# A change to a kernel

A Trainium2 kernel in raw Bass. Each change is traced through the code before it is run; then its result is given, and at the end why.

## The inputs

From the reference program:

~~~python
D_MODEL = 1024
BATCH = 1
SEQ = 512
DEPTH = 1
MEM_LEN = 256
A_HEADS = 8
A_HEAD_DIM = 64
A_WIDTH = A_HEADS * A_HEAD_DIM
MOBA_BLOCK = 256
MOBA_TOPK = 3
Q_BLOCK = 128
G_HEADS = 4
G_WIDTH = D_MODEL - A_WIDTH
G_HEAD_V = G_WIDTH // G_HEADS
G_KEY_WIDTH = G_WIDTH // 2
G_HEAD_K = G_KEY_WIDTH // G_HEADS
G_GATE_RANK = 16
G_GATE_NORM = 16.0
G_CHUNK = 64
MIX_WIDTH = A_WIDTH + G_WIDTH
IN_SPLITS = (A_WIDTH, A_WIDTH, A_WIDTH, G_KEY_WIDTH, G_KEY_WIDTH, G_WIDTH, G_GATE_RANK, G_WIDTH)
IN_COLS = 3 * A_WIDTH + 2 * G_KEY_WIDTH + G_WIDTH + G_GATE_RANK + G_WIDTH
X_HEADS = 4
X_HEAD_DIM = D_MODEL // X_HEADS
D_FF = 4 * D_MODEL
RP_BUCKETS = 32
RP_MAX_DIST = 128
EPS = 1e-6
GMLP_WIDTH = 512
GMLP_GROUPS = 4
GMLP_GROUP_DIM = GMLP_WIDTH // GMLP_GROUPS
CHUNK = 128
ATTN_PATTERNS = ((128, 1), (512, 4), (2048, 16))
N_ATTN_GROUPS = len(ATTN_PATTERNS)
HEADS_PER_GROUP = 4
HEAD_DIM = 128
ATTN_GROUP_WIDTH = HEADS_PER_GROUP * HEAD_DIM
ROPE_DIM = HEAD_DIM // 4
def setup_inputs(seed=0):
    out = dict(first_inputs(seed))
    for name, value in second_inputs(seed + 1).items():
        if name != "x":
            out[name + "_2"] = value
    return out
def setup_inputs(seed=0):
    import zlib
    import numpy as np
    out = dict(_drawn_inputs(seed))
    spreads = {}
    factors = {'norm_xattn': 8.0,
     'norm_mem': 6.001,
     'b_gate_2': 8.0,
     'ln_v_bias_2': 5.854,
     'norm_mlp': 3.855}
    for name, (base, spread) in spreads.items():
        noise = np.random.default_rng([zlib.crc32(name.encode()), seed]).standard_normal(out[name].shape)
        drawn = base * np.exp(spread * noise) if base else spread * noise
        out[name] = __import__('jax').numpy.asarray(drawn.astype(out[name].dtype))
    for name, factor in factors.items():
        out[name] = (out[name] * factor).astype(out[name].dtype)
    return out
~~~

## The kernel

This version passes the check below. Parts that the changes do not touch are left out, as marked.

~~~python
import math
from contextlib import ExitStack
from itertools import chain
import numpy as np
import concourse.bass as bass
from concourse import mybir
F32 = mybir.dt.float32
F32R = mybir.dt.float32r
I32 = mybir.dt.int32
ACT = mybir.ActivationFunctionType
ALU = mybir.AluOpType
AX = mybir.AxisListType
P = 128
T = 512
TT = T // P
D = 1024
KC = D // P
M = 256
# ... lines 19 to 25 left out
B_HEADS, B_DIM = 4, 128
PATTERNS = 3
RADIUS = 64
# ... lines 29 to 85 left out
        self.kind, self.banks, self.fill = kind, banks, fill
        self.n, self.h, self.p = n, h, p
        self.out, self.major, self.src, self.dst = out, major, src, dst
        self.rows, self.half, self.bank, self.blk, self.mid = rows, half, bank, blk, mid
        self.first, self.splits = first, splits
        self.ready, self.qk_ready, self.after = ready, qk_ready, after
# ... lines 92 to 97 left out
        self.part, self.sum_a, self.sq = part, sum_a, sq
# ... lines 99 to 104 left out
class Schedule:
# ... lines 106 to 112 left out
        self.mine, self.coming = [], [self.unit(("first", t)) for t in range(4)]
# ... lines 114 to 130 left out
    def add(self, kind, banks=(), counts=(), **more):
        fields = dict(more)
        for name, n in dict(counts).items():
            fields[name] = self.count(name, n)
        st = Step(kind, list(banks), [self.fill(b) for b in banks], **fields)
        (self.items if self.body is None else self.body).append(st)
        return st
# ... lines 138 to 150 left out
    def units_of(self, g):
        out, first = [], self.n_units
# ... lines 153 to 180 left out
        elif kind in UNITS:
# ... lines 182 to 185 left out
        self.before = (list(self.fills), dict(self.counts), self.group, self.n_units, self.n_raw, self.n_down)
# ... lines 187 to 218 left out
    def bank_steps(self, out, major, src, rows=KC, banks=4, halves=1, ready=None, blk=0, mid=None, dst=None, p=None,
# ... lines 220 to 222 left out
        self.mine = self.coming
# ... lines 224 to 228 left out
        free = [] if g == 0 else [(b, self.fills_of(b)) for b in ((3, 5) if pairs else (self.last_bank,))]
        for i in range(steps):
# ... lines 231 to 261 left out
            st = self.add("gemm", [bank], counts, out=out, major=major, src=src, rows=rows, half=half,
                          first=(b == 0), splits=splits, splits_lo=splits_lo, units=[self.placed(u) for u in self.mine],
# ... lines 264 to 272 left out
            elif fused or pairs:
                together.append(st)
                st.fused = together if together_at else None
                st.first = i < 2
# ... lines 277 to 290 left out
    def products(self, dst, first=False, last=False):
        g = self.group
        self.group += 1
        self.mine = self.coming
        self.coming = self.units_of(g + 1)
        if self.body is not None and self.group == self.before[2] + 4:
            for u, slot in zip(self.coming, self.again):
                u.slot = slot
        place = {u.slot: j for j, u in enumerate(self.mine)}
# ... lines 300 to 307 left out
        for j in range(7):
# ... lines 309 to 316 left out
            yield self.add("product", banks, n=j, dst=dst, first=first, last=last, splits=splits,
                           units=[self.placed(self.mine[j])], held=held, of=ends, sum_a=sums, sq=squared)
        self.last_bank = bank + 1
def at(count, turn, plus=0):
    value, growth = count
    if turn is None or growth == 0:
        return value + plus
    assert value + plus > 0
# ... lines 325 to 331 stand in the diff
WINDOW = 2 * P
BAND_PLACES = [(0, RADIUS, WINDOW - RADIUS), (1, 0, WINDOW), (2, 0, WINDOW), (3, 0, WINDOW - RADIUS)]
PAIRS = [(j, i) for i in range(TT) for j in range(i)]
def make_schedule():
# ... lines 336 to 341 left out
    def scale_rms(src, tt, at_):
        if at_ == "evac":
            at_ = ready()
        return s.add("scale_rms", src=src, n=tt, ready=at_)
    def scale_by(src, tt):
        st = s.add("scale", counts={"rstd": 1, "xn": 1}, src=src, n=tt)
        if tt == 0:
            s.scaled = st.xn
    def scale(src, tt, at_):
        scale_rms(src, tt, at_)
        scale_by(src, tt)
    def transposed(tiles, gains, dst, src, of=None):
        chunks = [4, 5, 6, 7, 0, 1, 2, 3] if src == "mix" else list(range(KC))
        st = s.add("turn", range(KC), {"hi": KC}, tiles=tiles, gains=gains, dst=dst, src=src, chunks=chunks,
                   ready=all_out() if src == "mix" else None, of=of)
# ... lines 357 to 369 left out
        st = s.add("moments", (), {"rstd": 1}, mode=mode, n=tt, yg=yg, mean=s.added["mix" if mode == "mix" else (mode, tt)])
# ... lines 371 to 374 left out
        st = s.add("apply", (), counts, mode=mode, n=tt, chunks=halves, rstd=[s.rstd_at[mode, tt], 0],
                   made=None if from_psum else [s.gained[mode, tt], 0], ready=s.gained[mode, tt] if from_psum else None)
# ... lines 377 to 381 left out
        st = s.add("again", (), {"rstd": 1, "sq_sum": 2}, n=tt, xrows=s.applied[tt], mean=s.added["again", tt])
        s.rstd_at["again", tt] = st.rstd[0]
    def gain(tt):
        st = s.add("gain", (), {"xn": 2}, n=tt, rstd=[s.rstd_at["again", tt], 0])
# ... lines 386 to 388 left out
        st = s.add("turn2", (b, b + 1), mode=mode, n=tt, xn=s.scaled_at[tt])
# ... lines 390 to 407 left out
    def filled_by(st):
        return [(b, f, 1) for b, f in zip(st.banks, st.fill)]
    def run_mlp(dst, after_last, last):
        def up(after=None):
            s.gemm("up", "T", "act", pairs=True, dst=dst, after=after)
        def down(first=False):
# ... lines 414 to 418 left out
        down(first=True)
# ... lines 420 to 427 left out
        for st in s.products(dst, last=True):
            pass
        after_last(filled_by(st))
        last(s.bank_steps("add", "tok", "act", rows=4, halves=2, dst=dst, by_tile=True, after=filled_by(st)))
# ... lines 432 to 476 left out
        st = s.add("mem_turn", banks, {"hi": len(chunks)}, chunks=chunks, xn=s.scaled)
# ... lines 478 to 491 left out
    for p in range(1, A_HEADS // 2):
# ... lines 493 to 505 left out
        else:
            go(steps, 1)
            first = s.items.pop()
# ... lines 509 to 520 left out
    st = s.add("og_turn", (4, 5, 6, 7), {"hi": 4})
# ... lines 522 to 528 left out
    def qk_split(h, evicted, earlier=None):
        s.add("qk_split", h=h, ready=evicted, of=earlier)
    def qk(banks, h, evicted=None):
        st = s.add("ca_qk", banks, {"smax": 1, "nmax": 1}, h=h, rstd=x_rstd)
# ... lines 533 to 555 left out
    xo = s.ahead(s.bank_steps("add", "tok", "mid", dst="x", blk=0, in_parts=True))
# ... lines 557 to 571 left out
    tile_by_tile(s.bank_steps("add", "tok", "mid", dst="x", blk=1), lambda tt: scale("x", tt, "evac"))
# ... lines 573 to 609 left out
    s.gemm("up", "T", "act", ready=act_ready, pairs=True)
    run_mlp("x", lambda taken: s.add("load2", ready=taken), first_end)
    go(s.project0, 16)
    for p in range(PATTERNS):
        s.gemm("v2", "tok", "act", p=p)
        v_ready, mine = ready(), roped[0]
# ... lines 616 to 618 left out
        qk = s.add("bt_qk", qk_banks(0), {"smax": 1}, h=0, p=p, roped=mine)
        for h in range(B_HEADS):
            go(steps, 1)
            t = s.add("bt_t", t_banks, h=h, p=p, ready=filled_by(qk))
            early = p > 0 and h + 1 < B_HEADS
            if early:
                qk = s.add("bt_qk", qk_banks(h + 1), {"smax": 1}, h=h + 1, p=p, roped=mine)
# ... lines 626 to 632 stand in the diff
        if p + 1 == PATTERNS:
            v_done, steps = ready(), s.bank_steps("u", "T", "act")
            go(steps, 1)
            s.add("bt_pv", (7,), h=h, p=p, ready=filled_by(t))
# ... lines 637 to 650 left out
    s.add("ybsplit", counts={"hi": 1}, ready=filled_by(ya))
    for n in range(2, 4):
        s.gemm("gate", "T", "act", blk=n)
    s.gemm("bra", "T", "mid", rows=4, halves=2, mid=0, ready=filled_by(ya))
# ... lines 655 to 659 left out
    first = list(s.bank_steps("mix", "tok", "act", ready=merged_ready, blk=0))
    guard("mix", ("sq_mix", first[-1].yg), (4, 8), EPS)
    steps, turned_at = s.bank_steps("mix", "tok", "act", blk=1), []
    for tt in range(TT):
        st = next(steps)
        s.gained["mix", tt] = filled_by(first[tt]) + filled_by(st)
# ... lines 666 to 701 left out
def two_blocks(nc, a, out):
    s = make_schedule()
    with ExitStack() as ctx:
        def sem(name):
            return ctx.enter_context(nc.semaphore(name))
        slab_bytes = 212800 + 8 * 1024
        base = -(-nc.sbuf_base // 64) * 64
        ctx.enter_context(nc.sbuf_tensor("slab", [P, slab_bytes], mybir.dt.uint8, align_bytes=64))
# ... lines 710 to 736 left out
        ident = const("ident", [P])
# ... lines 738 to 759 left out
        own = const("own", [P])
# ... lines 761 to 820 left out
        top_, low_ = slice(0, 2 * P), slice(2 * P, T)
# ... lines 822 to 828 left out
        n_band, n_own = TT * WINDOW, len(OWN) * P
        p_band = [slot(f"p_band{n}", 4, [n_band], n * 4 * n_band) for n in range(2)]
        p_own = [slot(f"p_own{n}", 4, [n_own], n * 4 * n_own) for n in range(2)]
        p_b = lambda st: (p_band if st.p == 0 else p_own)[st.h % 2]
        pt_band, pt_own = slot("pt_band", 4, [n_band], 8 * n_band), slot("pt_own", 4, [n_own], 8 * n_own)
        pt_b = lambda st: pt_band if st.p == 0 else pt_own
        v_b = slot("v_b", 3, [TT, 4 * P])
        u_b = [slot(f"u_b{p}", (0, 5, 1)[p], [B_HEADS, T]) for p in range(PATTERNS)]
# ... lines 837 to 845 left out
        psum = ctx.enter_context(nc.psum_tensor("banks", [P, 8, 512], F32))
        bias_dram = nc.dram_tensor("bias_dram", [A_HEADS, REL], F32).ap()
        skew_dram = nc.dram_tensor("skew_dram", [A_HEADS, P, REL], F32).ap()
        stat_dram = nc.dram_tensor("stat_dram", [PATTERNS, T, B_HEADS * 2], F32).ap()
        share_dram = nc.dram_tensor("share_dram", [PATTERNS, T * B_HEADS], F32).ap()
        bank_done = [sem(f"bank_done{b}") for b in range(8)]
        bank_free = [sem(f"bank_free{b}") for b in range(8)]
# ... lines 853 to 865 left out
        x_in = [sem(f"x_in{tt}") for tt in range(TT)]
        mem_in, cols_in, ident_in, const_in, glr_in, table_in = (
            sem(n) for n in ("mem_in", "cols_in", "ident_in", "const_in", "glr_in", "table_in"))
        glr_hi, glr_lo, gate_abs, gate_log, cum_made = (sem(n) for n in ("glr_hi", "glr_lo", "gate_abs", "gate_log", "cum_made"))
        pad_made, lev_diff, lev_exp, lev_made, far_exp, far_made, far_diff, own_clear = (
            sem(n) for n in ("pad_made", "lev_diff", "lev_exp", "lev_made", "far_exp", "far_made", "far_diff", "own_clear"))
        state_zero = sem("state_zero")
        sq_g, ss_g, rstd_g = sem("sq_g"), sem("ss_g"), sem("rstd_g")
        sig_made = sem("sig_made")
        max_x = sem("max_x")
        qk_hi, qk_lo = sem("qk_hi"), sem("qk_lo")
        smax, shares_made, row_scored = sem("smax"), sem("shares_made"), sem("row_scored")
        px_made = sem("px_made")
        bias_out, skew_out, near_in = sem("bias_out"), sem("skew_out"), sem("near_in")
# ... lines 880 to 900 left out
        def landed(kind, raw):
            if kind == "first":
# ... lines 903 to 948 left out
        def copies_of(st):
# ... lines 950 to 958 left out
                return va[:, b, :], full, 1.0, b != 1
            if st.out == "qa":
                return qa[:, b, :], full, A_DIM ** -0.5, b % 2 == 0
            if st.out == "ka":
                return ka[:, b, :], full, 1.0, b % 2 == 0
            if st.out == "qx":
                return qx[:, 4 * st.blk + b, :], full, X_DIM ** -0.5, b % 2 == 0
            if st.out == "v2":
                return v_b[:, b, :], full, 1.0, b % 2 == 0
            return None
        def blocks_of(p):
            return BAND if p == 0 else OWN
        block = ctx.enter_context(nc.Block())
        @block.sync
        def _(sp):
            for tt in range(TT):
                sp.dma_start(x[:, tt, :], a["x"][P * tt:P * tt + P, :]).then_inc(x_in[tt], 16)
                if tt == 1:
                    sp.dma_start(ident[:], a["ident"]).then_inc(ident_in, 16)
# ... lines 978 to 980 left out
            def load(kind, slot, tile, free, turn):
                wait(sp, lo_w, at(free, turn))
                t = at(tile, turn)
                src = a["weights"][t] if isinstance(t, int) else a["weights"][bass.ds(t, 1)].rearrange("o p w -> p (o w)")
                if kind == "raw":
                    sp.dma_start(w_raw[:, slot, :], src).then_inc(raw_in[slot], 16)
                else:
                    sp.dma_start(w_down[:, slot, :], src).then_inc(down_in[slot], 16)
# ... lines 989 to 1010 left out
            for tt in range(TT):
                for half in range(2):
                    cols_of = slice(512 * half, 512 * half + 512)
# ... lines 1014 to 1016 left out
        @block.tensor
        def _(pe):
# ... lines 1019 to 1028 left out
            def gemm(st, turn):
                if st.fused is None:
                    return
                if st.halved is not None:
# ... lines 1033 to 1038 left out
                for k in range(st.rows):
                    tile = k // 2 + st.half * (st.rows // 2)
                    if (st.first or st.fused) and k % 2 == 0:
                        pe.wait_ge(lo_w, at(st.units[tile][0], turn, 1))
                    if st.rows == 4 and st.out == "add" and st.first and st.half == 0 and k == 0:
                        pe.wait_ge(lo_a, at(st.part, turn))
                    if st.ready is not None:
# ... lines 1046 to 1054 left out
            def contract(st, k, tile, tokens=None):
                slot = st.units[tile][1]
                b, n = st.bank, st.nth
                if st.src == "mid":
                    m = k // 4 if st.mid is None else st.mid
                    act = (mid_hi[m][:, k % 4, :], mid_lo[m][:, k % 4, :])
                elif st.src == "memT":
# ... lines 1062 to 1064 left out
                w = [x_[:, slot, (k % 2) * 512:(k % 2) * 512 + 512] for x_ in (w_hi, w_lo)]
                start, stop = k == 0, k == st.rows - 1
                if st.major == "T":
                    lhs, wide = [x_[:, n * P:n * P + P] for x_ in w], M if st.src == "memT" else T
                    if tokens is not None:
                        return product(psum[:, b, tokens], lhs, [x_[:, tokens] for x_ in act], start, stop)
# ... lines 1071 to 1076 stand in the diff
            def part_of(steps, h, ready, turn):
                pe.wait_ge(lo_w, at(steps[0].units[h][0], turn, 1))
                wait_ready(pe, ready, turn)
                for st in steps:
# ... lines 1081 to 1086 left out
            def half_of(steps, side, ready, turn):
                tokens = slice(2 * P * side, 2 * P * side + 2 * P)
# ... lines 1089 to 1100 left out
            def handle(st, turn):
# ... lines 1102 to 1104 left out
                elif k == "part":
                    part_of(st.of, st.n, st.ready, turn)
                elif k == "half":
                    first, end = st.banks_of
                    half_of(st.of[first:end], 0, st.ready, turn)
                elif k == "turn2":
                    src = h_tok if st.mode == "final" else y
                    for g, b in enumerate(st.banks):
# ... lines 1113 to 1115 left out
                        for c in range(4):
                            mm = pe.transpose(psum[:, b, c * P:c * P + P], src[:, st.n, (4 * g + c) * P:(4 * g + c + 1) * P], ident[:])
# ... lines 1118 to 1129 left out
                elif k == "turn":
                    in_turn = lambda tt: (0, 1, 2, 4, 5, 6, 7, 3) if tt == 0 else range(KC)
                    for n, tt in [(n, tt) for tt in range(st.tiles) for n in in_turn(tt)]:
# ... lines 1133 to 1139 left out
                        if n == 0 and st.of in (None, "opening"):
                            pe.wait_ge(xn_made, at(st.src, turn, tt + 1))
# ... lines 1142 to 1227 left out
                elif k == "mem_turn":
                    pe.wait_ge(xn_made, at(st.xn, turn, MT))
                    for n, c in enumerate(st.chunks):
# ... lines 1231 to 1233 left out
                        for tt in range(MT):
                            mm = pe.transpose(psum[:, b, n % 2 * M + tt * P:n % 2 * M + tt * P + P], memn[:, tt, c * P:c * P + P], ident[:])
                        if n % 2 == 1:
                            mm.then_inc(bank_done[b], 1)
                elif k == "og_turn":
                    for c, b in enumerate(st.banks):
                        begin(b, st.fill[c], turn)
                        for tt in range(TT):
                            mm = pe.transpose(psum[:, b, tt * P:tt * P + P], sg[:, tt, c * P:c * P + P], ident[:])
                        mm.then_inc(bank_done[b], 1)
                elif k == "sa_qk":
                    for n, (head, i, bank, c0) in enumerate(SCORE_PLACES):
                        rows, b = slice(64 * head, 64 * head + 64), st.banks[bank]
# ... lines 1247 to 1250 left out
                        mm = pe.matmul(psum[:, b, c0:c0 + P * (i + 1)], qa[rows, st.n, i * P:i * P + P], ka[rows, st.n, 0:P * (i + 1)],
# ... lines 1252 to 1256 left out
                elif k == "sa_t":
                    for n in range(2 * len(CAUSAL)):
                        head, block = divmod(n, len(CAUSAL))
                        b = st.banks[n // 4]
                        if block == 0:
# ... lines 1262 to 1264 left out
                        mm = pe.transpose(psum[:, b, n % 4 * P:n % 4 * P + P], p_a[(2 * st.n + head) % 4][:, block * P:block * P + P], ident[:])
# ... lines 1266 to 1279 left out
                elif k == "bt_t":
                    blocks, src = blocks_of(st.p), p_b(st)
                    wait_ready(pe, st.ready, turn)
                    for n in range(len(blocks)):
# ... lines 1284 to 1291 stand in the diff
                    pe.wait_ge(qk_lo, 2 * st.h + 2)
                    for n in range(2):
                        b = st.banks[n]
                        begin(b, st.fill[n], turn)
# ... lines 1296 to 1302 left out
                elif k == "ca_t":
                    pe.wait_ge(px_made, st.h + 1)
                    for mt in range(MT):
                        b = st.banks[mt]
                        begin(b, st.fill[mt], turn)
                        for tt in range(TT):
                            mm = pe.transpose(psum[:, b, tt * P:tt * P + P], p_x[st.h][:, tt, mt * P:mt * P + P], ident[:])
                        mm.then_inc(bank_done[b], 1)
                elif k == "ca_pv":
                    wait_ready(pe, st.ready, turn)
                    for e in range(2):
# ... lines 1314 to 1316 left out
                        for mt in range(MT):
                            mm = product(psum[:, b, :], [x_[:, mt, at_e:at_e + P] for x_ in (vx_hi, vx_lo)],
                                         [x_[st.h][:, mt, :] for x_ in (pt_x, pt_x_lo)], mt == 0, mt == MT - 1)
                        mm.then_inc(bank_done[b], 1)
                elif k == "bt_qk":
                    pe.wait_ge(roped, at(st.roped, turn, 1))
                    q_b, k_b = qk_b["q"][st.p], qk_b["k"][st.p]
                    if st.p == 0:
                        for i, lo, w in BAND_PLACES:
# ... lines 1326 to 1328 left out
                            c0, k0 = i % 2 * WINDOW + lo, i * P - RADIUS + lo
                            mm = pe.matmul(psum[:, b, c0:c0 + w], q_b[:, st.h, i * P:i * P + P], k_b[:, st.h, k0:k0 + w],
# ... lines 1331 to 1339 left out
                        mm.then_inc(bank_done[b], 1)
                elif k == "bt_pv":
                    for b, fill in zip(st.banks, st.fill):
                        begin(b, fill, turn)
# ... lines 1344 to 1362 stand in the diff
                        mm.then_inc(bank_done[7], 1)
                elif k == "spatial":
                    pe.wait_ge(ws_in, 32)
                    pe.wait_ge(vn_made, TT)
# ... lines 1367 to 1373 left out
        @block.scalar
        def _(act):
# ... lines 1376 to 1380 left out
            def split(st, turn):
                for n, slot, kind, raw, load, free in st.splits:
                    split_waits(act, free, turn)
                    if kind == "first":
# ... lines 1385 to 1391 left out
                    act.activation(w_hi[:, slot, :], landed(kind, raw), ACT.Copy).then_inc(hi_w, 1)
            def part_hi(st, j, turn):
                if part_sums[j]:
                    act.wait_ge(sum_a, at(st.sum_a, turn, part_sums[j]))
                act.activation(a_hi[:, j], parts[j], ACT.Copy).then_inc(hi_a, 1)
# ... lines 1397 to 1401 left out
            def gemm(st, turn):
                if st.out != "up" or st.nth < TT - 1:
                    split(st, turn)
                b = st.bank
                filled = lambda: wait(act, bank_done[b], at(st.fill[0], turn, 1))
                plain = copies_of(st)
                if plain is not None and plain[3]:
                    filled()
                    act.activation(plain[0], plain[1], ACT.Copy, scale=plain[2]).then_inc(bank_free[b], 1)
                elif st.out == "vx":
                    filled()
                    act.activation(vx_hi[:, b, 512 * st.blk:512 * st.blk + 512], psum[:, b, :], ACT.Copy).then_inc(hi_made, 1)
                elif st.out == "rg":
                    filled()
                    act.activation(sg[:, b, :], psum[:, b, :], ACT.Sigmoid).then_inc(sig_made, 1)
                    if b == TT - 1:
                        tables()
                elif st.out == "mix":
                    filled()
# ... lines 1421 to 1424 left out
                elif st.out == "up":
                    filled()
                    wait(act, lo_a, at(st.part, turn))
# ... lines 1428 to 1430 left out
                elif st.out == "rope":
                    filled()
                    if b == 0 and st.after is not None:
                        act.wait_ge(roped, at(st.after, turn, 1))
                    act.activation(pack[ROPE_DIM * b:ROPE_DIM * b + ROPE_DIM, :], psum[0:ROPE_DIM, b, :], ACT.Copy
                                   ).then_inc(packed, 1)
                elif st.out == "u":
                    filled()
                    act.activation(ut[:, b, :], psum[:, b, :], ACT.Gelu_apprx_tanh).then_inc(bank_free[b], 1)
                elif st.out == "v":
                    filled()
                    act.activation(vt[:, b, :], psum[:, b, :], ACT.Gelu_apprx_tanh).then_inc(bank_free[b], 1)
                elif st.out == "gate":
                    filled()
# ... lines 1445 to 1452 left out
                elif st.out == "merge":
                    act.wait_ge(merged, at(st.merged, turn, 1))
                    act.activation(act_hi[:, 4 * st.half + b, :], gate[st.half][:, b, :], ACT.Copy).then_inc(hi_made, 1)
            def handle(st, turn):
                k = st.kind
                if k == "start":
                    split(st, turn)
                    if st.n == 1:
                        act.wait_ge(glr_in, 16)
                        act.wait_ge(pad_made, 2)
                        act.activation(g_both[:, :, 0:G_RANK], g_raw[:], ACT.Copy).then_inc(glr_hi, 1)
                        act.activation(g_both[:, :, 2 * G_RANK:3 * G_RANK], g_raw[:], ACT.Copy).then_inc(glr_hi, 1)
# ... lines 1465 to 1476 left out
                elif k == "whole":
                    act.wait_ge(sq_made, at(st.sq, turn))
                    act.wait_ge(lo_a, at(st.held, turn))
                    for c in range(4):
                        act.activation(act_hi[:, c, :], sq[:, c, :], ACT.Copy).then_inc(hi_a, 1)
# ... lines 1482 to 1487 left out
                elif k == "scale_rms":
                    src, junk = (mem, memn) if st.src == "mem" else (x, y)
# ... lines 1490 to 1502 left out
                elif k == "square":
                    tt, part = st.n, slice(512 * st.half, 512 * st.half + 512)
# ... lines 1505 to 1515 left out
                elif k == "moments":
# ... lines 1517 to 1521 left out
                    first = one(sumsq, 4)
                    if st.mode == "final":
                        first = one(sumsq, 12)
# ... lines 1525 to 1530 left out
                elif k == "again":
                    tt = st.n
                    halves = [sumsq[:, tt:tt + 1], sumsq[:, 12 + tt:13 + tt]]
                    for half in range(2):
                        act.wait_ge(x_rows, at(st.xrows, turn, half + 1))
                        part = slice(512 * half, 512 * half + 512)
# ... lines 1537 to 1542 left out
                elif k == "turned":
# ... lines 1544 to 1546 left out
                    act.activation(act_hi[:, 4 * g:4 * g + 4, st.n * P:st.n * P + P], psum[:, b, :].rearrange("q (c t) -> q c t", c=4),
                                   ACT.Copy).then_inc(hi_made, 1)
                elif k == "turn":
                    act.wait_ge(cols_in, 16)
                    for n_c, c in enumerate(st.chunks):
                        b, n = n_c, P * st.tiles
                        wait(act, bank_done[b], at(st.fill[n_c], turn, 1))
                        act.activation(act_hi[:, c, :], psum[:, b, 0:n], ACT.Copy, scale=col(st.gains[c], c)).then_inc(hi_made, 1)
# ... lines 1555 to 1576 left out
                elif k == "k_turn":
                    b = st.banks[0]
                    act.wait_ge(bank_done[b], at(st.fill[0], turn, 1))
                    act.activation(k_tok[:, 0:2].rearrange("q j p d -> q (j p d)"), psum[:, b, :], ACT.Copy).then_inc(bank_free[b], 1)
# ... lines 1581 to 1588 left out
                elif k == "mem_turn":
                    act.wait_ge(cols_in, 16)
                    for n, c in enumerate(st.chunks):
                        b = st.banks[n // 2]
                        act.wait_ge(bank_done[b], at(st.fill[n // 2], turn, 1))
                        act.activation(mem_hi[:, c, :], psum[:, b, n % 2 * M:n % 2 * M + M], ACT.Copy, scale=col("norm_mem", c)).then_inc(hi_made, 1)
                elif k == "og_turn":
                    for c, b in enumerate(st.banks):
                        act.wait_ge(bank_done[b], at(st.fill[c], turn, 1))
                    for c, b in enumerate(st.banks):
                        act.activation(mid_hi[1][:, c, :], psum[:, b, :], ACT.Copy, scale=col("g_norm")).then_inc(hi_made, 1)
# ... lines 1600 to 1608 left out
                elif k == "sa_t":
                    for g, b in enumerate(st.banks):
                        act.wait_ge(bank_done[b], at(st.fill[g], turn, 1))
                        act.activation(pt_a[:, 512 * g:512 * g + 512], psum[:, b, :], ACT.Copy).then_inc(bank_free[b], 1)
                elif k == "sa_out":
                    act.wait_ge(bank_done[2], at(st.of.fill[0], turn, 1))
                    act.activation(mid_hi[0][:, st.n, :], psum[:, 2, :], ACT.Copy).then_inc(hi_made, 1)
                elif k == "bt_t":
                    dst = pt_b(st)
                    n = len(blocks_of(st.p))
                    for part in range((n + 3) // 4):
                        w, b = min(4, n - 4 * part) * P, st.banks[part]
                        act.wait_ge(bank_done[b], at(st.fill[part], turn, 1))
                        act.activation(dst[:, 4 * part * P:4 * part * P + w], psum[:, b, 0:w], ACT.Copy).then_inc(bank_free[b], 1)
                elif k == "qk_split":
                    mine = slice(2 * st.h, 2 * st.h + 2)
# ... lines 1625 to 1627 left out
                    act.activation(qx_hi[:], qx[:, mine, :], ACT.Copy).then_inc(qk_hi, 1)
                    act.activation(kx_hi[:], kx[:, mine, :], ACT.Copy).then_inc(qk_hi, 1)
# ... lines 1630 to 1637 left out
                elif k == "ca_t":
                    for mt, b in enumerate(st.banks):
                        act.wait_ge(bank_done[b], at(st.fill[mt], turn, 1))
                        act.activation(pt_x[st.h][:, mt, :], psum[:, b, :], ACT.Copy).then_inc(hi_made, 1)
                elif k == "ca_pv":
                    for e in range(2):
                        b, c = st.banks[e], 2 * st.h + e
                        act.wait_ge(bank_done[b], at(st.fill[e], turn, 1))
                        act.activation(mid_hi[c // 4][:, c % 4, :], psum[:, b, :], ACT.Copy).then_inc(hi_made, 1)
                elif k == "bt_qk":
                    act.wait_ge(smax, at(st.smax, turn, 1))
                    for i in range(TT):
                        if st.p == 0:
                            _, lo, w = BAND_PLACES[i]
                            b, c0, p0, ends = st.banks[i // 2], i % 2 * WINDOW + lo, i * WINDOW + lo, i % 2 == 1
                        else:
                            b, c0, p0, w, ends = st.banks[0], i * P, i * P, P, i == TT - 1
                        ins = act.activation(p_b(st)[:, p0:p0 + w], psum[:, b, c0:c0 + w], ACT.Exp,
# ... lines 1656 to 1659 left out
                elif k == "bt_pv":
                    act.wait_ge(bank_done[7], at(st.fill[-1], turn, 1))
                    act.activation(natural(u_b[st.p][:, st.h, :], st.p), per_pattern(psum[:, 7, :], st.p), ACT.Copy
# ... lines 1663 to 1671 left out
                elif k == "ya":
                    act.wait_ge(merged, at(st.merged, turn, 1))
                    act.activation(mid_hi[0][:, st.n, :], ya_sum[:, st.n % 2, :], ACT.Copy).then_inc(hi_made, 1)
                elif k == "ybsplit":
                    act.wait_ge(yb_sum, 1)
                    wait_ready(act, st.ready, turn)
                    act.activation(mid_hi[1][:], u_b[0][:], ACT.Copy).then_inc(hi_made, 1)
# ... lines 1679 to 1681 left out
        @block.vector
        def _(dve):
# ... lines 1684 to 1693 left out
            def gemm(st, turn):
                late = st.out == "merge" or st.out == "up" and st.nth == TT - 1
                if not late:
                    split(st, turn)
                b = st.bank
                filled = lambda: wait(dve, bank_done[b], at(st.fill[0], turn, 1))
                plain = copies_of(st)
                if plain is not None and not plain[3]:
                    filled()
                    dve.tensor_scalar(plain[0], plain[1], plain[2], None, ALU.mult).then_inc(bank_free[b], 1)
                elif st.out == "vx":
                    part = slice(512 * st.blk, 512 * st.blk + 512)
                    dve.wait_ge(hi_made, at(st.hi, turn, 1))
                    dve.tensor_tensor(vx_lo[:, b, part], psum[:, b, :], vx_hi[:, b, part], ALU.subtract).then_inc(bank_free[b], 1)
                elif st.out == "rg":
                    dve.wait_ge(sig_made, b + 1)
                    dve.tensor_tensor(sg[:, b, :], psum[:, b, :], sg[:, b, :], ALU.mult).then_inc(bank_free[b], 1)
                elif st.out == "add":
                    filled()
# ... lines 1713 to 1718 left out
                    part = dst[:, st.nth, col0:col0 + 512]
                    dve.tensor_tensor(part, psum[:, b, :], part, ALU.add).then_inc(bank_free[b], 1)
                elif st.out == "up":
# ... lines 1722 to 1728 left out
                elif st.out == "mix":
                    dve.wait_ge(row_in, 16 * 4)
                    dve.wait_ge(sq_mix, at(st.yg, turn, 1))
                    cols_of = slice(512 * st.blk, 512 * st.blk + 512)
                    dve.tensor_tensor(h_tok[:, st.nth, cols_of], psum[:, b, :], row[:, cols_of], ALU.mult).then_inc(bank_free[b], 1)
                elif st.out == "bra":
                    filled()
                    g = gate[st.half][:, b, :]
                    dve.tensor_tensor(g, psum[:, b, :], g, ALU.mult).then_inc(bank_free[b], 1)
                elif st.out == "merge":
                    filled()
# ... lines 1740 to 1746 left out
            def qk_low(h):
                mine = slice(2 * h, 2 * h + 2)
                dve.wait_ge(qk_hi, 2 * h + 1)
                dve.tensor_tensor(qx_lo[:, mine, :], qx[:, mine, :], qx_hi[:], ALU.subtract).then_inc(qk_lo, 1)
                dve.wait_ge(qk_hi, 2 * h + 2)
                dve.tensor_tensor(kx_lo[:, mine, :], kx[:, mine, :], kx_hi[:], ALU.subtract).then_inc(qk_lo, 1)
            def handle(st, turn):
# ... lines 1754 to 1765 left out
                elif k == "product":
# ... lines 1767 to 1770 left out
                    for t, b in enumerate(st.banks):
                        dve.wait_ge(bank_done[b], at(st.fill[t], turn, 1))
                        rows, cols = INTO[st.n]
                        part = dst[:, 2 * rows + t, 512 * cols:512 * cols + 512]
                        if st.first and st.dst == "y" and st.n in OPENS:
                            dve.tensor_copy(part, psum[:, b, :]).then_inc(bank_free[b], 1)
                        else:
                            dve.tensor_tensor(part, psum[:, b, :], part, ALU.add).then_inc(bank_free[b], 1)
# ... lines 1779 to 1783 left out
                elif k == "scale":
                    src, dst = (mem, memn) if st.src == "mem" else (x, y)
                    tt = st.n
                    dve.wait_ge(rstd_made, at(st.rstd, turn, 1))
                    dve.tensor_scalar(dst[:, tt, :], src[:, tt, :], rstd[:, tt:tt + 1], None, ALU.mult).then_inc(xn_made, 1)
# ... lines 1789 to 1793 left out
                elif k == "square" and st.half == 1:
                    wait_ready(dve, st.ready, turn)
                    dve.wait_ge(row_in, 16 * st.row_n)
                    src = x if st.mode == "final" else y
                    dve.tensor_tensor(gained[st.mode][:, st.n, 512:D], src[:, st.n, 512:D], row[:, 512:D], ALU.mult).then_inc(xg_last, 1)
                    dve.wait_ge(xg_last, at(st.made, turn, 1))
                elif k == "apply":
# ... lines 1801 to 1810 left out
                    elif st.mode == "mix":
                        dve.wait_ge(x_rows, TT)
                        for half in range(2):
                            part = slice(512 * half, 512 * half + 512)
# ... lines 1815 to 1817 left out
                    else:
                        for half in st.chunks:
                            part = slice(512 * half, 512 * half + 512)
# ... lines 1821 to 1827 left out
                elif k == "gain":
# ... lines 1829 to 1831 left out
                    for half in range(2):
                        part = slice(512 * half, 512 * half + 512)
                        dve.scalar_tensor_tensor(y[:, tt, part], x[:, tt, part], rstd[:, 4 + tt:5 + tt], row3[:, part], ALU.mult, ALU.mult
                                                 ).then_inc(xn_made, 1)
                elif k == "lowered":
# ... lines 1837 to 1839 left out
                    part = (slice(None), slice(4 * g, 4 * g + 4), slice(st.n * P, st.n * P + P))
# ... lines 1841 to 1853 left out
                elif k == "gate":
# ... lines 1855 to 1862 left out
                    for pair in range(2):
                        for tt in range(TT):
                            part = slice(tt * P, tt * P + P)
# ... lines 1866 to 1893 left out
                elif k == "farprep":
                    dve.wait_ge(cum_made, 2)
                    for pair in range(2):
                        for tt in range(TT):
                            part = slice(tt * P, tt * P + P)
# ... lines 1899 to 1925 left out
                elif k == "glaout":
# ... lines 1927 to 1931 left out
                    for i in range(TT):
# ... lines 1933 to 1935 left out
                        for h in range(G_HEADS):
                            part = sg[:, i, h * P:h * P + P]
# ... lines 1938 to 1954 left out
                elif k == "sa_qk":
                    if st.n == 0:
                        dve.wait_ge(near_in, 16)
                    for head, i, bank, c0 in ((0, 3, 0, 0), (1, 3, 2, 0), (0, 2, 1, 0), (0, 0, 1, 3 * P), (1, 2, 3, 0), (1, 0, 3, 3 * P)):
# ... lines 1959 to 1962 left out
                        dve.tensor_reduce(nmax[:, h, i:i + 1], psum[:, b, c0:end], AX.X, ALU.max, negate=True).then_inc(smax, 1)
# ... lines 1964 to 1968 left out
                elif k == "sa_scale":
# ... lines 1970 to 1972 left out
                    for h in (2 * st.n, 2 * st.n + 1):
                        for i in range(TT):
                            n = CAUSAL.index((i, 0))
                            part = p_a[h % 4][:, n * P:(n + i + 1) * P]
                            ins = dve.tensor_scalar(part, part, rden[:, h, i:i + 1], None, ALU.mult)
# ... lines 1978 to 2008 left out
                elif k == "rope":
# ... lines 2010 to 2016 left out
                    for h in range(B_HEADS):
                        rows = slice(ROPE_DIM * h, ROPE_DIM * h + ROPE_DIM)
                        ins = dve.tensor_tensor(per_pattern(qk_b[st.dst][st.p][0:ROPE_DIM, h, :], st.p), natural(pack[rows, :], st.p),
                                                natural(turned[rows, :], st.p), ALU.add)
                    ins.then_inc(roped, 1)
# ... lines 2022 to 2027 stand in the diff
                            dve.wait_ge(bank_done[b], at(st.fill[i // 2], turn, 1))
                            rows = psum[:, b, c0:c0 + w]
                            then(dve.tensor_tensor(rows, rows, band[:, P - RADIUS + lo:P - RADIUS + lo + w], ALU.add))
                            ins = dve.tensor_reduce(mden[:, st.p, i, st.h, 0:1], rows, AX.X, ALU.max, negate=True)
                    else:
                        b = st.banks[0]
                        dve.wait_ge(bank_done[b], at(st.fill[0], turn, 1))
                        v = psum[:, b, :].rearrange("q (t k) -> q t k", t=TT)
                        mask = band[:, P:2 * P] if st.p == 1 else own[:]
                        then(dve.tensor_tensor(v, v, over(mask, TT), ALU.add))
# ... lines 2038 to 2048 stand in the diff
                    then(dve.tensor_tensor(least[:], low[:, 0], low[:, 1], ALU.min))
                    then(dve.tensor_tensor(least[:], least[:], low[:, 2], ALU.min))
                    for p in range(PATTERNS):
                        ins = dve.tensor_tensor(ex[:, p], least[:], low[:, p], ALU.subtract)
# ... lines 2053 to 2063 left out
                elif k == "ybsum":
                    wait_ready(dve, st.ready, turn)
                    for p in (1, 2):
                        dve.wait_ge(wide_in[p], 16)
                        then(dve.tensor_tensor(u_b[p][:], u_b[p][:], wide[p][:].rearrange("q t h -> q h t"), ALU.mult))
                    then(dve.tensor_tensor(u_b[1][:], u_b[1][:], u_b[2][:], ALU.add))
                    dve.wait_ge(yb_first, 1)
                    dve.tensor_tensor(u_b[0][:], u_b[0][:], u_b[1][:], ALU.add).then_inc(yb_sum, 1)
# ... lines 2072 to 2095 left out
                elif k == "ybsplit":
                    dve.wait_ge(hi_made, at(st.hi, turn, 1))
                    dve.tensor_tensor(mid_lo[1][:], u_b[0][:], mid_hi[1][:], ALU.subtract).then_inc(yb_split, 1)
            walk(dve, handle)
        @block.gpsimd
        def _(pool):
# ... lines 2102 to 2107 left out
            def load_row(parts):
                for name, c0, n in parts:
                    pool.dma_start(row[:, c0:c0 + n], a[name].partition_broadcast(P)).then_inc(row_in, 16)
            pool.dma_start(table[0:RP_BUCKETS, :], a["table"]).then_inc(table_in, 16)
            pool.dma_start(bucket[0:RP_BUCKETS, :], a["bucket"]).then_inc(table_in, 16)
            def handle(st, turn):
                k = st.kind
                if k == "tsum":
                    if st.ready is not None:
                        wait_ready(pool, st.ready, turn)
                    first = [4 * c for c in st.held]
# ... lines 2119 to 2123 left out
                    pool.wait_ge(sum_w, at(first, turn, 1))
# ... lines 2125 to 2127 left out
                    pool.wait_ge(sum_w, at(first, turn, 2))
# ... lines 2129 to 2173 left out
                elif k == "load2":
# ... lines 2175 to 2179 left out
                    pool.dma_start(own[:], a["own"]).then_inc(b2_in, 16)
                    pool.dma_start(ws_t[:], a["w_spatial_t"]).then_inc(ws_in, 16)
                    pool.dma_start(bs_row[:].rearrange("q g t -> q (g t)"), a["b_spatial_2"].partition_broadcast(P)).then_inc(ws_in, 16)
                elif k == "square" and st.half == 0 and (st.mode, st.n) != ("last", TT - 1):
                    wait_ready(pool, st.ready, turn)
                    pool.wait_ge(row_in, 16 * st.row_n)
                    src = x if st.mode == "final" else y
                    pool.tensor_tensor(gained[st.mode][:, st.n, 0:512], src[:, st.n, 0:512], row[:, 0:512], ALU.mult).then_inc(xg_first, 1)
# ... lines 2188 to 2210 left out
                elif k == "ybsum":
                    pool.wait_ge(wide_in[0], 16)
                    wait_ready(pool, st.ready, turn)
                    pool.tensor_tensor(u_b[0][:], u_b[0][:], wide[0][:].rearrange("q t h -> q h t"), ALU.mult).then_inc(yb_first, 1)
                elif k == "stats":
                    wait_ready(pool, st.ready, turn)
                    src, dst = mden[:, st.p].rearrange("q t h s -> q t (h s)"), stat_dram[st.p]
                    if st.p == 0:
                        pool.dma_start(dst.rearrange("(t q) v -> q t v", t=TT), src).then_inc(stat_out, 16)
                    else:
                        pool.dma_start(dst.rearrange("(m r) v -> m r v", r=4), src).then_inc(stat_out, 16)
# ... lines 2222 to 2275 left out
def lay_out(inputs):
# ... lines 2277 to 2280 left out
    for name, r0, rows, c0, n in GROUPS:
# ... lines 2282 to 2290 left out
    up = inputs["w_gate_up"][0]
# ... lines 2292 to 2309 left out
~~~

## The check

Each version is built for the chip and then run in the instruction-level simulator with its race detector on. The run must end, and the outputs must be finite and agree with the reference within bounds. A version can fail by a data race, a semaphore race, a deadlock, NaN or inf, wrong values, a read of memory that it has not written, or a refusal by the build. The simulator fills memory that was never written with NaN and refuses most reads of bytes that still belong to an earlier tile. The race detector takes semaphore waits and drains, with what follows from them, as order. Queue order serves between TensorE's matmuls and transposes, except in the row-tile case below; on another engine it does not order a compute instruction's write after an earlier compute instruction's read, whatever the distance. It also counts as data races, when nothing orders them, two engines on one PSUM bank and 32-partition quadrant, reads included; two matmuls from different row tiles of one tiling mode into one bank and quadrant; and two Pool instructions in which different Q7 cores both read or both write the same 16 partitions, the cores being counted from each operand's start partition. A wait on an engine's compute instruction covers its earlier compute instructions. Most reads of SBUF or PSUM bytes last written under another tensor's name are refused, padding included.

## Change 1, to the kernel above

~~~diff
--- before.py
+++ after.py
@@ -325,7 +325,7 @@
     return turn * growth + (value + plus)
 SIDE = (4, 5, 6, 7)
 CAUSAL = [(i, k) for i in range(TT) for k in range(i + 1)]
-BAND = [(n // 2, (n + 1) // 2) for n in range(2 * TT - 1)]
+BAND = [(n // 2, (n + 1) // 2 % TT) for n in range(2 * TT)]
 OWN = [(i, i) for i in range(TT)]
 SCORES = (3, 4, 5, 6, 7)
 SCORE_PLACES = [(0, 3, 0, 0), (1, 3, 2, 0), (0, 2, 1, 0), (1, 2, 3, 0), (0, 1, 4, 0), (1, 0, 3, 3 * P), (0, 0, 1, 3 * P), (1, 1, 4, 2 * P)]
@@ -626,7 +626,7 @@
             if p + 1 < PATTERNS:
                 go(steps, 1)
             if p + 1 < PATTERNS or h + 1 < B_HEADS:
-                s.add("bt_pv", (6, 7) if p == 0 else (7,), h=h, p=p, ready=filled_by(t) + (v_ready if h == 0 else []))
+                s.add("bt_pv", (7,), h=h, p=p, ready=filled_by(t) + (v_ready if h == 0 else []))
             if not early and h + 1 < B_HEADS:
                 qk = s.add("bt_qk", qk_banks(h + 1), {"smax": 1}, h=h + 1, p=p, roped=mine)
         go(steps, 16)
@@ -1071,6 +1071,10 @@
                     return product(psum[:, b, 0:wide], lhs, act, start, stop)
                 if st.out == "v2" and st.p > 0:
                     act = [x_.rearrange("q (m r) -> q r m", r=4)[:, n, :] for x_ in act]
+                elif st.out == "v2" and n == 0:
+                    act = [x_.rearrange("q (m r) -> q m r", r=RADIUS)[:, 0:8:7, :] for x_ in act]
+                elif st.out == "v2":
+                    act = [x_[:, n * P - RADIUS:n * P + RADIUS] for x_ in act]
                 else:
                     act = [x_[:, n * P:n * P + P] for x_ in act]
                 return product(psum[:, b, :], act, w, start, stop)
@@ -1284,8 +1288,11 @@
                         b = st.banks[n // 4]
                         if n % 4 == 0:
                             begin(b, st.fill[n // 4], turn)
-                        c0 = n * P + (RADIUS if st.p == 0 else 0)
-                        mm = pe.transpose(psum[:, b, n % 4 * P:n % 4 * P + P], src[:, c0:c0 + P], ident[:])
+                        block = src[:, n * P:n * P + P]
+                        if st.p == 0 and n in (0, len(blocks) - 1):
+                            first = 1 if n == 0 else 0
+                            block = src.rearrange("q (m r) -> q m r", r=RADIUS)[:, first:first + 15:14, :]
+                        mm = pe.transpose(psum[:, b, n % 4 * P:n % 4 * P + P], block, ident[:])
                         if n % 4 == 3 or n == len(blocks) - 1:
                             mm.then_inc(bank_done[b], 1)
                 elif k == "ca_qk":
@@ -1344,19 +1351,11 @@
                     wait_ready(pe, st.ready, turn)
                     mine = slice(st.h * P, st.h * P + P)
                     if st.p == 0:
-                        lower, upper = (psum[:, b, :] for b in st.banks)
-                        low, up = slice(0, RADIUS), slice(RADIUS, P)
-                        block = lambda n: pt_band[:, n * P:n * P + P]
-                        for i in range(TT):
-                            out_i = slice(i * P, i * P + P)
-                            own = pe.matmul(lower[:, out_i], v_b[low, i, mine], block(2 * i)[low], start=True, stop=(i == TT - 1))
-                            pe.matmul(upper[:, out_i], v_b[up, i, mine], block(2 * i)[up], start=True, stop=(i == 0))
-                            if i + 1 < TT:
-                                pe.matmul(lower[:, out_i], v_b[low, i + 1, mine], block(2 * i + 1)[low], start=False, stop=True)
-                            if i > 0:
-                                earlier = pe.matmul(upper[:, out_i], v_b[up, i - 1, mine], block(2 * i - 1)[up], start=False, stop=True)
-                        own.then_inc(bank_done[st.banks[0]], 1)
-                        earlier.then_inc(bank_done[st.banks[1]], 1)
+                        for i, j in BAND:
+                            n = 2 * i + (i != j)
+                            mm = pe.matmul(psum[:, 7, i * P:i * P + P], v_b[:, j, mine], pt_band[:, n * P:n * P + P],
+                                           start=(i == j), stop=(i != j))
+                        mm.then_inc(bank_done[7], 1)
                     else:
                         for i in range(TT):
                             mm = pe.matmul(psum[:, 7, i * P:i * P + P], v_b[:, i, mine], pt_own[:, i * P:i * P + P], start=True, stop=True)
@@ -2022,6 +2021,9 @@
                 elif k == "bt_qk":
                     if st.p == 0 and st.h == 0:
                         dve.wait_ge(x_rows, TT)
+                    if st.p == 0 and st.h < 2:
+                        dve.memset(p_b(st)[:, 0:RADIUS], 0.0)
+                        dve.memset(p_b(st)[:, n_band - RADIUS:n_band], 0.0)
                     if st.p == 0:
                         for i, lo, w in BAND_PLACES:
                             b, c0 = st.banks[i // 2], i % 2 * WINDOW + lo
@@ -2038,11 +2040,6 @@
                         ins = dve.tensor_reduce(mden[:, st.p, :, st.h, 0], v, AX.X, ALU.max, negate=True)
                     then(ins)
                     dve.tensor_scalar(nbias[:, st.h, :], mden[:, st.p, :, st.h, 0], B_DIM ** -0.5, None, ALU.mult).then_inc(smax, 1)
-                elif k == "bt_pv" and st.p == 0:
-                    dve.wait_ge(bank_done[6], at(st.fill[0], turn, 1))
-                    dve.wait_ge(bank_free[7], at(st.fill[1], turn, 1))
-                    part = u_b[0][:, st.h, :]
-                    dve.tensor_tensor(part, psum[:, 6, :], part, ALU.add).then_inc(bank_free[6], 1)
                 elif k == "joint":
                     dve.wait_ge(nat_in, 16)
                     low, d_ = nat[:, :, :, :, 0], nat[:, :, :, :, 1]
~~~

### Trace

1. Inventory, in the diff's order.
   - `BAND`: 8 pairs instead of 7.
   - `bt_pv` for p 0: takes bank 7 only, no longer 6 and 7.
   - `contract`: new token slices of `act` for `v2` at p 0.
   - `bt_t`: new source columns of `p_band`.
   - PE `bt_pv`: one bank, eight K=128 matmuls, one increment of `bank_done[7]`.
   - DVE `bt_qk`: two memsets of `p_band` edges for h 0 and 1.
   - DVE `bt_pv`: the branch that added bank 6 into `u_b[0]` is removed.

2. `BAND`. `(n + 1) // 2 % TT` groups from the left. n=0 gives (0,0), n=1 (0,1), n=2 (1,1), n=3 (1,2), n=6 (3,3), n=7 (3, 4 % 4) = (3,0). The length is 8, equal to `n_band // P` = 1024 / 128.

3. V tiles. `act` has 512 token columns. For n=0, r=64 gives m=8, and `0:8:7` picks m=0 and 7: partitions 0-63 of `v_b[:, 0]` hold tokens 0-63, and 64-127 hold tokens 448-511. For n=1 the slice is 64:192, for n=3 it is 320:448. All 512 tokens appear once. The slice has 2 x 64 = 128 columns, the same stationary width. Do these columns exist yet? `go(s.project0, 16)` runs before `v2` at p 0, and T-major projections read all 512 tokens, so a cross-tile read adds nothing unready on the PE queue.

4. Is a stationary operand with free dims [2, 64] legal? Partitions come from dim 0, and later dims are steps inside the partition, as the Trainium skill's SBUF page states. FWL has a column-step condition, but the skill's TensorE page excludes FP32 from FWL, and for narrower operands treats it as automatic. No stated rule forbids two free dims. A builder shape test is not printed, so some risk stays.

5. Columns of `p_band`. Window i starts at column 256i, key 128i-64. `BAND_PLACES` writes 64..255 for i=0, 256..767 for i=1 and 2, and 768..959 for i=3. Columns 0..63 and 960..1023 are never written by Exp.
   - n=0: `first`=1, slice 1:16:14 picks m=1 and 15, columns 64..127 (keys 0-63) and 960..1023 (edge).
   - n=1: columns 128..255, keys 64-191.
   - n=3: columns 384..511, window 1 offset 128, keys 192-319.
   - n=6: columns 768..895, keys 320-447.
   - n=7: `first`=0, slice 0:15:14 picks m=0 and 14, columns 0..63 (edge) and 896..959 (keys 448-511).
   Both ends read an edge, so the memsets are load-bearing.

6. Pairing in `bt_pv`. (0,0): block 0, partitions 0-63 are keys 0-63 against tokens 0-63, and the upper half is edge against tokens 448-511. (0,1): block 1, keys 64-191 against `v_b` tile 1, the same tokens. (1,2): block 3, keys 192-319 against tile 2. (3,3): block 6, keys 320-447 against tile 3. (3,0): block 7, lower half edge against tokens 0-63, upper half keys 448-511 against tokens 448-511. With zero edges every product is the right one.

7. Accumulation. For each i, `start` is true at i==j and false on the next matmul, into columns 128i. The skill's PSUM page says a start clears bits over the whole bank and not data. (1,1) clears after columns 0-127 are complete, so each pair's second matmul adds to bits its first set. The order (0,0),(0,1),(1,1),... never has two groups open. The old row-tile split is gone, so no row-tile conflict arises in bank 7.

8. Memsets: who zeroes each buffer? `p_b(st)` is `p_band[h % 2]`, and h 0 and 1 cover both. At h=2 and 3 Exp writes the same inner columns, so the edges remain zero. Could another name overwrite the edges in between? `p_own` and `pt_own` share region 4 but are written only at p 1 and 2. `pt_band` begins at byte 8192, past `p_band1`'s end at 4096+4096.

9. Does PE see the zeros? DVE issues the memsets, then the tensor ops, then the increment of `smax`. ACT does `act.wait_ge(smax, ...)` before Exp. PE's `bt_t` does `wait_ready` on `filled_by(qk)`, the releases of the qk banks. The release increments stand in lines left out after the Exp. A wait on a DVE instruction covers its earlier ones, so memset to smax to Exp to transpose is a chain.

10. Can a memset hit the previous user of region 4? It precedes the DVE wait on the qk `bank_done`, so it is earlier than the old first writer. Before it DVE has evacuated `v2` tiles 1 and 3 after their `bank_done`, which orders earlier PE reads, has passed the waits inside `rope`, and at h=0 passes `dve.wait_ge(x_rows, TT)`. The previous tenant of region 4 is in lines left out; nothing printed shows an open reader. At h=1 the only printed users of `p_band1` start with that same step.

11. `bt_t` evacuation. ACT has n=8, `(8 + 3) // 4` = 2 parts of 512 columns, ending at 1024, the declared size of `pt_band`. PE increments at n=3 and n=7, once per bank, as before with n=3 and 6. Columns 896..1023 of `pt_band`, now read by block 7, are written by part 1. At p 1 and 2 there are 4 blocks and one increment.

12. PE reads `pt_band` in `bt_pv` after `filled_by(t)`, ACT's releases, with `v_ready` at h=0 for V. These waits are unchanged.

13. Removed DVE branch. It waited `bank_done[6]` and `bank_free[7]` and released bank 6. `Step.fill` is counted from the banks passed, so dropping 6 from the tuple drops the fill together with the release. Bank 7 is filled once by PE, and ACT waits `st.fill[-1]`, now `fill[0]` of a one-element list. No count is left unmatched.

14. Who finishes `u_b[0]` now? ACT's copy of bank 7 alone. Its later reader, Pool's `ybsum`, waits `st.ready` and `wide_in[0]`. The p=2 evacuations on the same ACT queue release bank 7 later, and a wait on one covers the earlier copies. The expression that forms this `ready` is left out, but the step list gives later fills of bank 7, and the shares also pass through DMA after all patterns.

15. Weighing. Indices, pairings, flags and counts all agree. The riskiest new access is the edge read of `p_band` by transposes 0 and 7. It is closed by `dve.memset(p_b(st)[:, 0:RADIUS], 0.0)` and its partner, both ahead of the `smax` increment. What remains is the hidden tenant of region 4 and a possible builder objection to a two-dim stationary operand. The forecast is a pass.

Verdict before the run: it passes the check (chance of passing: 81 in 100).

### Result

The version was refused by the build.

~~~text
AssertionError: matmul: the stationary operand (lhsT) lowers to [[4096, 128], [448, 2], [1, 64]], which must be a [K, M] pattern with exactly one free dimension (got 3 dims including the partition dim); slice or rearrange lhsT so its free dims merge (the compiler back end: "RHS AP can only have one free dimension")
  line 1108, in handle: gemm(st, turn)
  line 1050, in gemm: mm = contract(one, k, tile)
  line 1080, in contract: return product(psum[:, b, :], act, w, start, stop)
  line 1020, in product: pe.matmul(out_ap, lhs[0], rhs[0], start=start, stop=False, skip_group_check=goes_on)
~~~

## Trying a fix

The message refuses the stationary operand of a `v2` matmul: [4096, 128] is the partition dim, and [448, 2], [1, 64] are two free dims that cannot merge. It comes from `[:, 0:8:7, :]`, the `n == 0` slice this change added: groups of 64 columns, 7 * 64 = 448 apart. Step 4 judged that shape permissible. The Trainium skill's transpose is in.T @ identity, so `bt_t`'s `first:first + 15:14` makes the same slip, 14 * 64 = 896 apart. A repair that keeps the new `BAND` pairing must place tokens 448-511 and 0-63 in one V tile with single-dim stationaries. Projecting natural tiles and shifting by 64 partitions at evacuation does so without 64-column matmuls. With tokens 448-511 in the lower half, blocks 0 and 7 are plain columns 0..127 and 896..1023, so both slips go.

~~~diff
--- before.py
+++ after.py
@@ -1072,8 +1072,4 @@
                 if st.out == "v2" and st.p > 0:
                     act = [x_.rearrange("q (m r) -> q r m", r=4)[:, n, :] for x_ in act]
-                elif st.out == "v2" and n == 0:
-                    act = [x_.rearrange("q (m r) -> q m r", r=RADIUS)[:, 0:8:7, :] for x_ in act]
-                elif st.out == "v2":
-                    act = [x_[:, n * P - RADIUS:n * P + RADIUS] for x_ in act]
                 else:
                     act = [x_[:, n * P:n * P + P] for x_ in act]
@@ -1289,9 +1285,5 @@
                         if n % 4 == 0:
                             begin(b, st.fill[n // 4], turn)
-                        block = src[:, n * P:n * P + P]
-                        if st.p == 0 and n in (0, len(blocks) - 1):
-                            first = 1 if n == 0 else 0
-                            block = src.rearrange("q (m r) -> q m r", r=RADIUS)[:, first:first + 15:14, :]
-                        mm = pe.transpose(psum[:, b, n % 4 * P:n % 4 * P + P], block, ident[:])
+                        mm = pe.transpose(psum[:, b, n % 4 * P:n % 4 * P + P], src[:, n * P:n * P + P], ident[:])
                         if n % 4 == 3 or n == len(blocks) - 1:
                             mm.then_inc(bank_done[b], 1)
@@ -1407,4 +1399,7 @@
                 if plain is not None and plain[3]:
                     filled()
+                    if st.out == "v2" and st.p == 0:
+                        act.activation(v_b[RADIUS:P, b, :], psum[0:RADIUS, b, :], ACT.Copy)
+                        plain = (v_b[0:RADIUS, (b + 1) % TT, :], psum[RADIUS:P, b, :], 1.0)
                     act.activation(plain[0], plain[1], ACT.Copy, scale=plain[2]).then_inc(bank_free[b], 1)
                 elif st.out == "vx":
@@ -1700,4 +1695,7 @@
                 if plain is not None and not plain[3]:
                     filled()
+                    if st.out == "v2" and st.p == 0:
+                        dve.tensor_scalar(v_b[RADIUS:P, b, :], psum[0:RADIUS, b, :], 1.0, None, ALU.mult)
+                        plain = (v_b[0:RADIUS, (b + 1) % TT, :], psum[RADIUS:P, b, :], 1.0)
                     dve.tensor_scalar(plain[0], plain[1], plain[2], None, ALU.mult).then_inc(bank_free[b], 1)
                 elif st.out == "vx":
~~~

Every stationary operand named is contiguous again. Four banks fill all eight halves of `v_b` once, and the second copy's increment covers the first, so counts stay. The `rope` copies already shift partitions. The new risk is that the lower half of tiles 1 to 3 is written one bank earlier, and by the other engine, over whatever held region 3 before. The edge memsets carry the same kind of risk for region 4. Neither earlier tenant is printed, but a pass is likelier. Chance of passing: 77 in 100.

The patched version passed the check.

The run confirms that the patched version builds and agrees with the reference; it was not run on a chip. The patch cures the fault, since no stationary operand that the change touched keeps two free dims. It gives up the shifted projection slices, and p 0 now takes two evacuation copies per bank instead of one. The `bt_t` hunk was not tested alone, so that its old slices made the same slip is inferred from the skill's formula and not shown by a run. The forecast's worry over the earlier tenants rested on left-out lines.

## Why change 1 failed

The rule comes from the build's message: a matmul's `lhsT` is a [K, M] pattern with exactly one free dimension. Two runs of 64 columns merge only at a step of 64. Before the change these lines met the rule: `[:, n * P:n * P + P]` is one run, and the p > 0 slice `[:, n, :]` is one dimension of step 4.

On a chip. The build refuses this version, so no program exists and nothing reaches a chip.

The trace in hindsight. Step 4 went wrong. It asked the right question, then said "No stated rule forbids two free dims" and left "some risk". That rested on the absence of a rule. What it took from the SBUF page is how an operand's partitions are addressed, and that alone does not make two free dimensions legal in a stationary operand. Step 3 had counted 2 x 64 = 128 columns and called it "the same stationary width", without checking whether the two runs merge. The count is right, but it does not settle the shape. Step 15 then named the edge read of `p_band` as the riskiest new access and forecast a pass, with the builder's objection, which decided the result, only as a remainder.

Step 5 checked the columns of the `bt_t` edge slices but not their legality. The skill's TensorE page gives a transpose as `out = in.T @ identity`, which suggests that the data takes the stationary place, so transposes 0 and 7 would likely have been refused next (not run). The patched version has neither slice. The memsets, the `bt_pv` pairing and its flags, which the trace cleared, all stand in the patched version.

To carry over. When a change gives a matmul a new stationary slice, lower it to [step, count] pairs and see that its free dimensions merge into one. Do the same for the data operand of a PE transpose, which likely falls under the same rule.
